# Per-token transposes of keys and values in the mLSTM mixer: VectorE evacuation schedule at the hand-over to the head loop

A Trainium2 kernel in raw Bass, reviewed for correctness before it was run.

## The reference

~~~python
import math
import jax, jax.numpy as jnp
from jax import lax
import numpy as np
D_MODEL = 1024
BATCH = 1
SEQ = 512
DEPTH = 2
DEC_BATCH = 8
DEC_SEQ = 8
PAST_LEN = 2048
PAGE_SIZE = 128
N_MIXERS = 2
N_MLA_LAYERS = (DEPTH + 1) // 2
N_MLSTM_LAYERS = DEPTH // 2
MLA_HEADS = 16
MLA_NOPE = 64
MLA_ROPE = 32
MLA_V = 64
Q_RANK = 384
KV_RANK = 256
MLA_IN = Q_RANK + KV_RANK + MLA_ROPE
MLA_SCALE = (MLA_NOPE + MLA_ROPE) ** -0.5
ROPE_BASE = 10000.0
Q_BLOCK = 128
MLSTM_HEADS = 4
MLSTM_DK = 128
MLSTM_DV = 256
MLSTM_QK = MLSTM_HEADS * MLSTM_DK
MLSTM_HV = MLSTM_HEADS * MLSTM_DV
MLSTM_IN = 2 * MLSTM_QK + 2 * MLSTM_HV + 2 * MLSTM_HEADS
MLSTM_CHUNK = 64
GATE_CAP = 15.0
D_FF = 2816
PLE_DIM = 256
NORM_EPS = 1e-6
kernel_name = 'hybrid_mla_mlstm_macaron_step'
def rmsnorm(x, g):
    x32 = x.astype(jnp.float32)
    y = x32 * lax.rsqrt(jnp.mean(x32 * x32, axis=-1, keepdims=True) + NORM_EPS)
    return (y * g.astype(jnp.float32)).astype(x.dtype)
def swiglu(h, w_in, w_out):
    a, b = jnp.split(h @ w_in, 2, axis=-1)
    return (jax.nn.silu(a) * b) @ w_out
def rope(x, pos):
    half = x.shape[-1] // 2
    inv = ROPE_BASE ** (-jnp.arange(half, dtype=jnp.float32) / half)
    ang = pos.astype(jnp.float32)[:, None] * inv[None, :]
    cos = jnp.cos(ang)[:, None, :]
    sin = jnp.sin(ang)[:, None, :]
    x32 = x.astype(jnp.float32)
    x1, x2 = x32[..., :half], x32[..., half:]
    return jnp.concatenate([x1 * cos - x2 * sin, x1 * sin + x2 * cos], axis=-1).astype(x.dtype)
def mla_project(h, pos, w_in, g_q, g_kv, w_uq):
    z = h @ w_in
    cq = rmsnorm(z[..., :Q_RANK], g_q)
    ckv = rmsnorm(z[..., Q_RANK:Q_RANK + KV_RANK], g_kv)
    kr = rope(z[..., Q_RANK + KV_RANK:][:, :, None, :], pos)[:, :, 0, :]
    q = jnp.einsum('btr,rhd->bthd', cq, w_uq)
    q_nope = q[..., :MLA_NOPE]
    q_rope = rope(q[..., MLA_NOPE:], pos)
    return q_nope, q_rope, ckv, kr
def latent_attend(q_nope, q_rope, ckv, kr, q_pos, k_pos, w_uk):
    q_abs = jnp.einsum('...qhd,rhd->...qhr', q_nope, w_uk)
    s = jnp.einsum('...qhr,...kr->...hqk', q_abs, ckv) + jnp.einsum('...qhd,...kd->...hqk', q_rope, kr)
    s = s.astype(jnp.float32) * MLA_SCALE
    s = jnp.where(k_pos[None, :] <= q_pos[:, None], s, -jnp.inf)
    p = jax.nn.softmax(s, axis=-1).astype(ckv.dtype)
    return jnp.einsum('...hqk,...kr->...qhr', p, ckv)
def mla_attend_prompt(q_nope, q_rope, ckv, kr, w_uk):
    b, t = q_nope.shape[0], q_nope.shape[1]
    qb = math.gcd(Q_BLOCK, t)
    nb = t // qb
    pos = jnp.arange(t)
    def blocks(a):
        return jnp.moveaxis(a.reshape((b, nb, qb) + a.shape[2:]), 1, 0)
    def one(args):
        qn, qr, qp = args
        return latent_attend(qn, qr, ckv, kr, qp, pos, w_uk)
    o = lax.map(one, (blocks(q_nope), blocks(q_rope), pos.reshape(nb, qb)))
    return jnp.moveaxis(o, 0, 1).reshape(b, t, MLA_HEADS, KV_RANK)
def mla_attend_sample(q_nope, q_rope, ckv_new, kr_new, cache_ckv, cache_krope, layer, page_table, w_uk):
    past = page_table.shape[1] * cache_ckv.shape[2]
    t = q_nope.shape[1]
    q_pos = past + jnp.arange(t)
    k_pos = jnp.arange(past + t)
    def one(args):
        pt, qn, qr, cn, kn = args
        ck = cache_ckv[layer, pt].reshape(past, KV_RANK).astype(cn.dtype)
        kk = cache_krope[layer, pt].reshape(past, MLA_ROPE).astype(kn.dtype)
        ck = jnp.concatenate([ck, cn], axis=0)
        kk = jnp.concatenate([kk, kn], axis=0)
        return latent_attend(qn, qr, ck, kk, q_pos, k_pos, w_uk)
    return lax.map(one, (page_table, q_nope, q_rope, ckv_new, kr_new))
def mla_output(o_lat, w_uv, w_out):
    b, t = o_lat.shape[0], o_lat.shape[1]
    v = jnp.einsum('bthr,rhv->bthv', o_lat, w_uv).reshape(b, t, MLA_HEADS * MLA_V)
    return v @ w_out
def mlstm_chunkwise(q, k, v, ig, lf, C0, n0, m0):
    b, t = q.shape[0], q.shape[1]
    L = math.gcd(MLSTM_CHUNK, t)
    nc = t // L
    def chunks(a):
        a = jnp.swapaxes(a, 1, 2)
        a = a.reshape(a.shape[:2] + (nc, L) + a.shape[3:])
        return jnp.moveaxis(a, 2, 0)
    causal = jnp.tril(jnp.ones((L, L), dtype=bool))
    def step(carry, inp):
        C, n, m = carry
        qc, kc, vc, ic, fc = inp
        bcum = jnp.cumsum(fc, axis=-1)
        logD = ic[..., None, :] + bcum[..., :, None] - bcum[..., None, :]
        logD = jnp.where(causal, logD, -jnp.inf)
        m_t = jnp.maximum(bcum + m[..., None], jnp.max(logD, axis=-1))
        decay = jnp.exp(bcum + m[..., None] - m_t)
        S = jnp.einsum('bhtd,bhsd->bhts', qc, kc) * jnp.exp(logD - m_t[..., None])
        num = jnp.einsum('bhts,bhsv->bhtv', S, vc) + decay[..., None] * jnp.einsum('bhtd,bhdv->bhtv', qc, C)
        den = jnp.sum(S, axis=-1) + decay * jnp.einsum('bhtd,bhd->bht', qc, n)
        h = num / jnp.maximum(jnp.abs(den), jnp.exp(-m_t))[..., None]
        m_new = m_t[..., -1]
        w_s = jnp.exp(ic + bcum[..., -1:] - bcum - m_new[..., None])
        carry_decay = jnp.exp(bcum[..., -1] + m - m_new)
        C_new = carry_decay[..., None, None] * C + jnp.einsum('bhs,bhsd,bhsv->bhdv', w_s, kc, vc)
        n_new = carry_decay[..., None] * n + jnp.einsum('bhs,bhsd->bhd', w_s, kc)
        return (C_new, n_new, m_new), h
    (C, n, m), hs = lax.scan(step, (C0, n0, m0), (chunks(q), chunks(k), chunks(v), chunks(ig), chunks(lf)))
    hs = jnp.moveaxis(hs, 0, 2).reshape(b, MLSTM_HEADS, t, MLSTM_DV)
    return jnp.swapaxes(hs, 1, 2), (C, n, m)
def softcap(x):
    return GATE_CAP * jnp.tanh(x / GATE_CAP)
def mlstm_mixer(h, C0, n0, m0, w_in, b_i, b_f, g_head, w_out):
    b, t = h.shape[0], h.shape[1]
    z = h @ w_in
    cuts = [MLSTM_QK, 2 * MLSTM_QK, 2 * MLSTM_QK + MLSTM_HV, 2 * MLSTM_QK + 2 * MLSTM_HV,
            2 * MLSTM_QK + 2 * MLSTM_HV + MLSTM_HEADS]
    q, k, v, o, ig, fg = jnp.split(z.astype(jnp.float32), cuts, axis=-1)
    q = q.reshape(b, t, MLSTM_HEADS, MLSTM_DK) * (MLSTM_DK ** -0.5)
    k = k.reshape(b, t, MLSTM_HEADS, MLSTM_DK)
    v = v.reshape(b, t, MLSTM_HEADS, MLSTM_DV)
    ig = softcap(ig + b_i.astype(jnp.float32))
    lf = jax.nn.log_sigmoid(softcap(fg + b_f.astype(jnp.float32)))
    hh, state = mlstm_chunkwise(q, k, v, ig, lf, C0.astype(jnp.float32), n0.astype(jnp.float32),
                                m0.astype(jnp.float32))
    hh = hh * lax.rsqrt(jnp.mean(hh * hh, axis=-1, keepdims=True) + NORM_EPS)
    hh = hh.reshape(b, t, MLSTM_HV) * g_head.astype(jnp.float32)
    out = (jax.nn.sigmoid(o) * hh).astype(h.dtype)
    return out @ w_out, state
def setup_inputs(seed: int = 0) -> dict:
    key = jax.random.key(seed)
    keys = list(jax.random.split(key, 40))
    def nrm(shape, scale=1.0):
        return jax.random.normal(keys.pop(), shape, jnp.float32) * scale
    def gain(shape):
        return 1.0 + nrm(shape, 0.02)
    n_pages = PAST_LEN // PAGE_SIZE
    n_pool = (5 * DEC_BATCH * n_pages) // 4
    page_table = jax.random.permutation(keys.pop(), n_pool)[:DEC_BATCH * n_pages]
    page_table = page_table.reshape(DEC_BATCH, n_pages).astype(jnp.int32)
    nA, nB = N_MLA_LAYERS, N_MLSTM_LAYERS
    return {
        'x_prompt': nrm((BATCH, SEQ, D_MODEL)),
        'x_sample': nrm((DEC_BATCH, DEC_SEQ, D_MODEL)),
        'cache_ckv': nrm((nA, n_pool, PAGE_SIZE, KV_RANK)),
        'cache_krope': nrm((nA, n_pool, PAGE_SIZE, MLA_ROPE)),
        'state_C': nrm((nB, DEC_BATCH, MLSTM_HEADS, MLSTM_DK, MLSTM_DV), MLSTM_DK ** -0.5),
        'state_n': nrm((nB, DEC_BATCH, MLSTM_HEADS, MLSTM_DK)),
        'state_m': nrm((nB, DEC_BATCH, MLSTM_HEADS)),
        'page_table': page_table,
        'p_prompt': nrm((DEPTH, BATCH, SEQ, PLE_DIM)),
        'p_sample': nrm((DEPTH, DEC_BATCH, DEC_SEQ, PLE_DIM)),
        'g_ffa': gain((DEPTH, D_MODEL)),
        'w_ffa_in': nrm((DEPTH, D_MODEL, 2 * D_FF), D_MODEL ** -0.5),
        'w_ffa_out': nrm((DEPTH, D_FF, D_MODEL), D_FF ** -0.5),
        'g_mix': gain((DEPTH, D_MODEL)),
        'g_ffb': gain((DEPTH, D_MODEL)),
        'w_ffb_in': nrm((DEPTH, D_MODEL, 2 * D_FF), D_MODEL ** -0.5),
        'w_ffb_out': nrm((DEPTH, D_FF, D_MODEL), D_FF ** -0.5),
        'g_ple': gain((DEPTH, D_MODEL)),
        'w_ple_gate': nrm((DEPTH, D_MODEL, D_MODEL), D_MODEL ** -0.5),
        'w_ple_proj': nrm((DEPTH, PLE_DIM, D_MODEL), PLE_DIM ** -0.5),
        'w_mla_in': nrm((nA, D_MODEL, MLA_IN), D_MODEL ** -0.5),
        'g_q_lat': gain((nA, Q_RANK)),
        'g_kv_lat': gain((nA, KV_RANK)),
        'w_uq': nrm((nA, Q_RANK, MLA_HEADS, MLA_NOPE + MLA_ROPE), Q_RANK ** -0.5),
        'w_uk': nrm((nA, KV_RANK, MLA_HEADS, MLA_NOPE), KV_RANK ** -0.5),
        'w_uv': nrm((nA, KV_RANK, MLA_HEADS, MLA_V), KV_RANK ** -0.5),
        'w_mla_out': nrm((nA, MLA_HEADS * MLA_V, D_MODEL), (MLA_HEADS * MLA_V) ** -0.5),
        'w_mlstm_in': nrm((nB, D_MODEL, MLSTM_IN), D_MODEL ** -0.5),
        'b_igate': nrm((nB, MLSTM_HEADS), 0.1),
        'b_fgate': jnp.linspace(3.0, 6.0, MLSTM_HEADS, dtype=jnp.float32)[None, :] + nrm((nB, MLSTM_HEADS), 0.1),
        'g_mlstm_head': gain((nB, MLSTM_HV)),
        'w_mlstm_out': nrm((nB, MLSTM_HV, D_MODEL), MLSTM_HV ** -0.5),
        'g_final': gain((D_MODEL,)),
    }
def reference(x_prompt, x_sample, cache_ckv, cache_krope, state_C, state_n, state_m, page_table,
              p_prompt, p_sample, g_ffa, w_ffa_in, w_ffa_out, g_mix, g_ffb, w_ffb_in, w_ffb_out,
              g_ple, w_ple_gate, w_ple_proj, w_mla_in, g_q_lat, g_kv_lat, w_uq, w_uk, w_uv, w_mla_out,
              w_mlstm_in, b_igate, b_fgate, g_mlstm_head, w_mlstm_out, g_final):
    seq = x_prompt.shape[1]
    dec_seq = x_sample.shape[1]
    past = page_table.shape[1] * cache_ckv.shape[2]
    positions = (jnp.arange(seq), past + jnp.arange(dec_seq))
    xs = [x_prompt, x_sample]
    ps = (p_prompt, p_sample)
    ckv_out, kr_out = ([], []), ([], [])
    C_out, n_out, m_out = ([], []), ([], []), ([], [])
    for i in range(DEPTH):
        j = i // N_MIXERS
        for g in range(2):
            x = xs[g]
            pos = positions[g]
            x = x + 0.5 * swiglu(rmsnorm(x, g_ffa[i]), w_ffa_in[i], w_ffa_out[i])
            h = rmsnorm(x, g_mix[i])
            if i % N_MIXERS == 0:
                q_nope, q_rope, ckv, kr = mla_project(h, pos, w_mla_in[j], g_q_lat[j], g_kv_lat[j], w_uq[j])
                if g == 0:
                    o_lat = mla_attend_prompt(q_nope, q_rope, ckv, kr, w_uk[j])
                else:
                    o_lat = mla_attend_sample(q_nope, q_rope, ckv, kr, cache_ckv, cache_krope, j,
                                              page_table, w_uk[j])
                mix = mla_output(o_lat, w_uv[j], w_mla_out[j])
                ckv_out[g].append(ckv)
                kr_out[g].append(kr)
            else:
                if g == 0:
                    nb = x.shape[0]
                    C0 = jnp.zeros((nb, MLSTM_HEADS, MLSTM_DK, MLSTM_DV), jnp.float32)
                    n0 = jnp.zeros((nb, MLSTM_HEADS, MLSTM_DK), jnp.float32)
                    m0 = jnp.zeros((nb, MLSTM_HEADS), jnp.float32)
                else:
                    C0, n0, m0 = state_C[j], state_n[j], state_m[j]
                mix, (C, n, m) = mlstm_mixer(h, C0, n0, m0, w_mlstm_in[j], b_igate[j], b_fgate[j],
                                             g_mlstm_head[j], w_mlstm_out[j])
                C_out[g].append(C)
                n_out[g].append(n)
                m_out[g].append(m)
            x = x + mix
            x = x + 0.5 * swiglu(rmsnorm(x, g_ffb[i]), w_ffb_in[i], w_ffb_out[i])
            gate = jax.nn.sigmoid(rmsnorm(x, g_ple[i]) @ w_ple_gate[i])
            x = x + gate * (ps[g][i] @ w_ple_proj[i])
            xs[g] = x
    y_prompt = rmsnorm(xs[0], g_final)
    y_sample = rmsnorm(xs[1], g_final)
    return (y_prompt, y_sample,
            jnp.stack(ckv_out[0]), jnp.stack(kr_out[0]), jnp.stack(ckv_out[1]), jnp.stack(kr_out[1]),
            jnp.stack(C_out[0]), jnp.stack(n_out[0]), jnp.stack(m_out[0]),
            jnp.stack(C_out[1]), jnp.stack(n_out[1]), jnp.stack(m_out[1]))
_drawn_inputs = setup_inputs
def setup_inputs(seed=0):
    import zlib
    import numpy as np
    out = dict(_drawn_inputs(seed))
    spreads = {}
    factors = {'g_ffa': 3.191,
     'g_ffb': 4.44,
     'g_ple': 8.0,
     'g_q_lat': 8.0,
     'g_kv_lat': 3.039,
     'g_mlstm_head': 7.4,
     'g_final': 2.873}
    for name, (base, spread) in spreads.items():
        noise = np.random.default_rng([zlib.crc32(name.encode()), seed]).standard_normal(out[name].shape)
        drawn = base * np.exp(spread * noise) if base else spread * noise
        out[name] = __import__('jax').numpy.asarray(drawn.astype(out[name].dtype))
    for name, factor in factors.items():
        out[name] = (out[name] * factor).astype(out[name].dtype)
    return out
~~~

## The kernel before

This version failed with a data race:

~~~text
RaceCondition: Single-core race (core 0)
WRITE(Vt_109) without proper synchronization with prior op WRITE(Vt_109) which is DVE instruction #1158, but this WRITE is only synchronized with DVE instructions through #1154.
Prior Instruction I-6057 : DVE TensorCopy wait:S[kv_t]>=11 out=[dt.float32@Vt_109_set+771:[[5140, 128], [1028, 4], [1, 128]]] in=[dt.float32@ps_set+2048:[[4096, 128], [1, 512]]]  update:S[kv_c]++1
Current Instruction I-6060 : DVE TensorCopy wait:S[kv_t]>=11 out=[dt.float32@Vt_109_set+771:[[5140, 128], [1028, 4], [1, 128]]] in=[dt.float32@ps_set+2048:[[4096, 128], [1, 512]]]  update:S[kv_c]++1
~~~

Parts that the change does not touch are left out, as marked.

~~~python
from contextlib import ExitStack
import numpy as np
import concourse.bass as bass
from concourse import mybir
ACT = mybir.ActivationFunctionType
ALU = mybir.AluOpType
AX = mybir.AxisListType
F32 = mybir.dt.float32
F32R = mybir.dt.float32r
BF16 = mybir.dt.bfloat16
P = 128
D = 1024
NC_D = D // P
FF = 2816
NC_F = FF // P
TP, TS = 512, 64
T = TP + TS
TA = 320
SPANS = (slice(0, TA), slice(TA, T))
NB, TB = 8, 8
NTT = 5
EPS = 1e-6
NH, NOPE, ROPE, VD = 16, 64, 32, 64
QR, KR = 384, 256
PAGE, NPG = 128, 16
SCALE = (NOPE + ROPE) ** -0.5
LH, DK, DV = 4, 128, 256
CAP = 15.0
PD = 256
UNIT = 112
RAW, SPLIT = 4, 2
NEG = -1e30
FF_PARTS = [(0, 6), (6, 12), (12, 17), (17, 22)]
GAINS = ["ffa0", "mix0", "ffb0", "ple0", "ffa1", "mix1", "ffb1", "ple1", "final", "head"]
GCOL = {n: i * NC_D for i, n in enumerate(GAINS)}
GCOL["q"], GCOL["kv"] = 80, 83
NG = 85
C_ID, C_ONE, C_ROPE, C_BLK, C_SEL, C_TRI, C_STRI = 0, 128, 136, 712, 720, 1232, 1360
NCF = 1424
B_ID, B_CAUSAL, B_SAMPLE = 0, 128, 256
NCB = 768
STAGES = [("embed", 8, 8)]
# ... lines 43 to 52 left out
NPANEL = _p
# ... lines 54 to 62 left out
def hybrid_step(nc, ins, outs):
    I = ins
    with ExitStack() as ctx:
        def sem(name):
            return ctx.enter_context(nc.semaphore(name))
# ... lines 68 to 92 left out
        TMP = whole.at
# ... lines 94 to 108 left out
        ps = nc.psum_tensor("ps", [P, 8, 512], F32)
# ... lines 110 to 130 left out
        NORMS = ["ffa0", "mix0", "ffb0", "ple0", "ffa1", "mix1", "ffb1", "ple1", "final"]
        XG = {n: 8 * i for i, n in enumerate(NORMS)}
        AC = {n: 8 * i + (5 if i > 1 else 0) for i, n in enumerate(NORMS)}
# ... lines 134 to 140 left out
        QA = mu.put("QA", [P, 3, NB * TB * NH])
# ... lines 142 to 146 left out
        Q = mu1.put("Q", [P, 2, T])
        mu2 = Region(nc, X0, X1)
        KEYS = NPG * PAGE + TS
        S = mu2.put("S", [P, 2, KEYS + P - TS])
        KT = mu2.put("KT", [P, 2, 3, 512])
# ... lines 152 to 154 left out
        PP = mxx.put("PP", [P, 2, 1280])
        PT = mxx.put("PT", [P, 2, 1280])
        Vp = mxx.put("Vp", [P, 4, P])
        Kp = mxx.put("Kp", [P, 2, TP])
        WT = mxx.put("WT", [P, 2, KR])
# ... lines 160 to 168 left out
        QT = [0, P, 3 * P, 6 * P]
        KO = [0, 4 * P, 7 * P, 9 * P]
# ... lines 171 to 187 left out
        PM, PH, PO = P0["mla_in"], P0["mla_heads"], P0["mla_out"]
# ... lines 189 to 349 left out
        def mla_dves(dve, v, link, rms, added):
# ... lines 351 to 402 left out
            LP = 2 * 3 + 2
# ... lines 404 to 722 left out
        QDW = TS + TB
# ... lines 724 to 729 left out
        SD = (SDa, SDb)
# ... lines 731 to 738 left out
        RB = lt.put("RB", [P, T])
        lt2 = Region(nc, lt.at, whole.end)
        RA, RC, RD = (lt.put(n, [P, T]) for n in ("RA", "RC", "RD"))
        RE = lt.put("RE", [P, 2 * TS + NB])
# ... lines 743 to 747 left out
        SO = [0, 4 * P, 7 * P, 9 * P, 10 * P]
        GP, IP, LO = P0["mlstm_gates"], P0["mlstm_in"], P0["mlstm_out"]
        GT, IT, LT = T0["mlstm_gates"], T0["mlstm_in"], T0["mlstm_out"]
        OP = IP + 16
# ... lines 752 to 764 left out
        def mlstm_loads(sp, load):
            w = I["w_mlstm_in"][0].rearrange("(c p) n -> p c n", p=P)
            G = 2 * LH * DK + 2 * LH * DV
# ... lines 768 to 815 left out
                    pool.wait_ge(l_hi, c + 1)
                    pool.tensor_tensor(gTl[:, c, :], so[:, c, :], gTh[:, c, :].bitcast(F32),
                                       ALU.subtract).then_inc(l_lo, 1)
            for k in range(2, 8):
                lower(LO + k, 0, 8)
        def mlstm_acts(act, upper, root, square, norm):
            upper(GP + 1, 0, 8)
            root(norm, D); norm += 1
            with nc.allow_non_contiguous_dma(reason="biases and stabilisers, a word each"):
                act.dma_start(bg[0:LH, 0:1], I["b_igate"].rearrange("a h -> h a")).then_inc(st_ready, 16)
                act.dma_start(bg[0:LH, 1:2], I["b_fgate"].rearrange("a h -> h a")).then_inc(st_ready, 16)
                act.dma_start(m0[0:LH, :], I["state_m"][0].rearrange("b h -> h b")).then_inc(st_ready, 16)
            act.wait_ge(panel_used, GP)
            act.dma_start(nst0[:, :], I["state_n"][0].rearrange("b h k -> (b h) k")).then_inc(st_ready, 16)
            upper(IP + 1, 0, 8)
            act.wait_ge(g_dve, 1)
            act.activation(RA[0:LH, :], RA[0:LH, :], ACT.Tanh, bias=bg[0:LH, 0:1], scale=1.0 / CAP)
            act.activation(RB[0:LH, :], RB[0:LH, :], ACT.Tanh, bias=bg[0:LH, 1:2], scale=1.0 / CAP).then_inc(g_act, 1)
            act.wait_ge(g_act, 1)
            act.activation(RC[0:LH, :], RB[0:LH, :], ACT.Exp, scale=-CAP).then_inc(g_act, 1)
            upper(IP + 2, 0, 8)
            act.wait_ge(g_dve, 2)
            act.activation(RB[0:LH, :], RD[0:LH, :], ACT.Ln).then_inc(g_act, 1)
            for k in range(2, 11):
                upper(IP + 1 + k, 0, 8)
            act.wait_ge(wc_in, 1)
            act.activation(wC[:, :], wC[:, :], ACT.Exp).then_inc(wc_ex, 1)
            act.activation(eC[:, :], cols[:, 20:40], ACT.Exp, scale=-1.0).then_inc(wc_ex, 1)
            for k in range(11, 18):
                upper(IP + 1 + k, 0, 8)
            def decays(h):
                act.wait_ge(l_gb, h + 1)
                act.activation(dec[:, h % 2, :], ps[:, B1, TS:2 * TS + NB], ACT.Exp).then_inc(l_dec, 1)
                act.wait_ge(l_md, h + 1)
                if h > 1:
                    act.wait_ge(l_num, 5 * (h - 1))
                for s in range(NTT):
                    n = P if s < 4 else TS
                    Dm, bias = SD[h % 2], cols[0:n, 4 * s + h:4 * s + h + 1]
                    ins = act.activation(Dm[0:n, SO[s]:SO[s] + n], Md[0:n, s * P:s * P + n], ACT.Exp, bias=bias, scale=-1.0)
                    if s < 3:
                        ins = act.activation(Dm[:, SO[s] + P:SO[s + 1]], ps[:, B0, (s + 1) * P:TP], ACT.Exp, bias=bias, scale=-1.0)
                    ins.then_inc(l_D, 1)
            def weighted_keys(h):
                if h:
                    act.wait_ge(l_cp, h)
                for s in range(4):
                    ins = act.activation(kw[:, s, :], kt[:, s, h, :], ACT.Copy, scale=wC[:, 4 * s + h:4 * s + h + 1])
                ins.then_inc(l_kw, 1)
            def row_squares(h, j):
                n = P if j < 4 else TS
                act.wait_ge(l_nu, 5 * h + j + 1)
                if 5 * h + j >= 2:
                    act.wait_ge(l_sq, 5 * h + j - 1)
                act.activation(junk[0:n, (5 * h + j) % 2, :], nu[0:n, j, 0:DV], ACT.Square,
                               accum_out=den[0:n, 5 + j:6 + j]).then_inc(l_sq, 1)
            decays(0)
            act.wait_ge(kv_c, 24)
            weighted_keys(0)
            for h in range(LH):
                upper(OP + 2 * h + 3, 0, 8)
                if h:
                    act.wait_ge(l_scaled, h)
                for j in range(4):
                    row_squares(h, j)
                for c in (2 * h, 2 * h + 1):
                    act.wait_ge(tile_taken, IT + 17 + c)
                    act.activation(so[:, c, :], so[:, c, :], ACT.Sigmoid).then_inc(o_sig, 1)
                if h < LH - 1:
                    decays(h + 1)
                row_squares(h, 4)
                if h < LH - 1:
                    upper(OP + 2 * h + 4, 0, 8)
                    weighted_keys(h + 1)
                for c in (0, 1):
                    act.wait_ge(l_out, 4 * h + 2 * c + 2)
                    act.activation(gTh[:, 2 * h + c, :], so[:, 2 * h + c, :], ACT.Copy).then_inc(l_hi, 1)
            for k in range(2, 9):
                upper(LO + k, 0, 8)
            return norm
        def mlstm_dves(dve, v, link, rms, added):
            rms()
            dve.wait_ge(st_ready, 64)
            link(dve.tensor_scalar(bg[0:LH, :], bg[0:LH, :], 1.0 / CAP, None, ALU.mult))
            dve.wait_ge(panel_used, GP + 1)
            link(dve.tensor_tensor(RA[0:LH, :], slot(GT)[0:LH, :], r[0:LH, :], ALU.mult))
            dve.tensor_tensor(RB[0:LH, :], slot(GT)[32:32 + LH, :], r[32:32 + LH, :], ALU.mult).then_inc(tile_taken, 1)
            dve.wait_ge(tile_taken, GT + 1)
            dve.memset(den[:, 0:15], 0.0).then_inc(g_dve, 1)
            L = slice(0, LH)
            rows = lambda t: t[0:LH, 0:TP]
            segs = lambda t: t[0:LH, TP:T].rearrange("h (b t) -> h b t", t=TB)
            link(dve.memset(cols[:, :], 0.0))
            link(dve.memset(m_mul[L, :], 1.0))
            link(dve.memset(m_add[L, :], 0.0))
            link(dve.memset(segs(m_mul)[:, :, 0:1], 0.0))
            link(dve.memset(segs(m_add)[:, :, 0:1], NEG))
            link(dve.memset(Vt[:, :, :, DV:DV + 1], 1.0))
            def evacuate(t):
                dst = (qk[:, 2 * t, :] if t < 4 else qk[:, 2 * t - 7, :] if t < 8 else vT[:, t - 8, :] if t < 16
                       else so[:, t - 16, :])
                s = slot(IT + min(t, 16))
                dve.wait_ge(panel_used, IP + t + 1)
                if t < 4:
                    dve.scalar_tensor_tensor(out=dst, in0=s, scalar=DK ** -0.5, in1=r[:, :],
                                             op0=ALU.mult, op1=ALU.mult).then_inc(tile_taken, 1)
                else:
                    dve.tensor_tensor(dst, s, r[:, :], ALU.mult).then_inc(tile_taken, 1)
            def by_tokens(e):
                b = 4 + 2 * (e % 2)
                dve.wait_ge(kv_t, e + 1)
                src, src_s = ps[:, b, :].rearrange("p (j d) -> p j d", d=P), ps[0:TS, b + 1, 0:P]
                if e < 4:
                    dst, dst_s = kt[:, 0:4, e, :], kt[0:TS, 4, e, :]
                else:
                    h, o = (e - 4) // 2, P * ((e - 4) % 2)
                    dst, dst_s = Vt[:, 0:4, h, o:o + P], Vt[0:TS, 4, h, o:o + P]
                dve.tensor_copy(dst, src).then_inc(kv_c, 1)
                dve.tensor_copy(dst_s, src_s).then_inc(kv_c, 1)
            for t in range(16):
                evacuate(t)
                if t == 0:
                    dve.wait_ge(g_act, 2)
                    dve.tensor_scalar(RD[L, :], RC[L, :], 1.0, None, ALU.add).then_inc(g_dve, 1)
                    dve.wait_ge(g_dve, 2)
                if t == 1:
                    dve.wait_ge(g_act, 3)
                    link(dve.tensor_scalar(RD[L, :], RD[L, :], 1.0, None, ALU.subtract))
                    link(dve.reciprocal(RD[L, :], RD[L, :]))
                if t == 2:
                    link(dve.tensor_tensor(RC[L, :], RC[L, :], RD[L, :], ALU.mult))
                    link(dve.scalar_tensor_tensor(out=RB[L, :], in0=RB[L, :], scalar=-1.0, in1=RC[L, :],
                                                  op0=ALU.mult, op1=ALU.mult))
                    link(dve.tensor_tensor_scan(RC[L, :], m_mul[L, :], RB[L, :], 0.0, ALU.mult, ALU.add))
                if t == 3:
                    link(dve.scalar_tensor_tensor(out=RA[L, :], in0=RA[L, :], scalar=CAP, in1=RC[L, :],
                                                  op0=ALU.mult, op1=ALU.subtract))
                    link(dve.tensor_tensor_scan(RB[L, :], m_add[L, :], RA[L, :], 0.0, ALU.add, ALU.max))
                    mb = m0[0:LH, :].rearrange("h (b a) -> h b a", a=1).to_broadcast([LH, NB, TB])
                    link(dve.tensor_tensor(segs(RB), segs(RB), mb, ALU.max))
                    dve.tensor_tensor(RD[L, :], RC[L, :], RB[L, :], ALU.add).then_inc(m_ready, 1)
                    end = segs(RB)[:, :, TB - 1:TB]
                    link(dve.tensor_copy(RE[L, 0:TS].rearrange("h (b t) -> h b t", t=TB), end.to_broadcast([LH, NB, TB])))
                    link(dve.tensor_tensor(RE[L, TS:2 * TS].rearrange("h (b t) -> h b t", t=TB), mb, segs(RB), ALU.subtract))
                    dve.tensor_tensor(RE[L, 2 * TS:2 * TS + NB].rearrange("h (b a) -> h b a", a=1),
                                      m0[0:LH, :].rearrange("h (b a) -> h b a", a=1), end, ALU.subtract).then_inc(g_dve, 1)
                if t >= 5:
                    by_tokens(t - 5)
                if t == 6:
                    dve.wait_ge(ct2, 1)
                    link(dve.tensor_copy(cols[:, 0:16], ps[:, 5, 256:272]))
                    link(dve.tensor_copy(cols[0:TS, 16:20], ps[0:TS, 5, 272:276]))
                    link(dve.tensor_copy(cols[:, 20:36], ps[:, 5, 276:292]))
                    link(dve.tensor_copy(cols[0:TS, 36:44], ps[0:TS, 5, 292:300]))
                    link(dve.tensor_copy(cols[:, 44:48], ps[:, 5, 300:304]))
                    link(dve.tensor_copy(nT[:, :], ps[:, 5, 320:352]))
                    mt_ = cols[:, 44:48].rearrange("p (a h) -> p a h", a=1).to_broadcast([P, 4, LH])
                    link(dve.memset(wC[:, 16:20], 0.0))
                    link(dve.tensor_tensor(wC[:, 0:16].rearrange("p (s h) -> p s h", h=LH),
                                           cols[:, 0:16].rearrange("p (s h) -> p s h", h=LH), mt_, ALU.subtract))
                    dve.tensor_tensor(wC[0:TS, 16:20], cols[0:TS, 16:20], cols[0:TS, 40:44], ALU.subtract).then_inc(wc_in, 1)
                if t == 12:
                    dve.wait_ge(wc_ex, 2)
                    wm = wC[0:TS, 16:20].rearrange("p (h a) -> p h a", a=1).to_broadcast([TS, LH, NB])
                    bm = cf[0:TS, C_BLK:C_BLK + NB].rearrange("p (a b) -> p a b", a=1).to_broadcast([TS, LH, NB])
                    link(dve.tensor_tensor(Wm[0:TS, :, :], wm, bm, ALU.mult))
            tri = cf[:, C_TRI:C_TRI + P].rearrange("p (a t) -> p a t", a=1).to_broadcast([P, 4, P])
            nTh = lambda h: nT[:, :].rearrange("p (b h) -> p b h", h=LH)[:, :, h:h + 1]
            diag = qdm[:, :].rearrange("p (b w) -> p b w", w=QDW)[:, :, 0:TB]
            def stabilisers(h):
                dve.wait_ge(l_gb, h + 1)
                if h:
                    dve.wait_ge(l_D, NTT * h)
                dve.tensor_tensor(Md[:, 0:TP].rearrange("p (s t) -> p s t", s=4),
                                  ps[:, B0, :].rearrange("p (s t) -> p s t", s=4), tri, ALU.add)
                dve.tensor_tensor(Md[0:TS, TP:T], ps[0:TS, B1, 0:TS], cf[0:TS, C_STRI:C_STRI + TS], ALU.add).then_inc(l_md, 1)
            def weigh(h):
                for s, (bank, o, there) in enumerate([(B2, 0, 1), (B3, 0, 3), (B4, 0, 5), (B4, 256, 5), (B3, 384, 3)]):
                    dve.wait_ge(l_S, NTT * h + there)
                    dve.wait_ge(l_D, NTT * h + s + 1)
                    w, n = (SO[s + 1] - SO[s], P) if s < 4 else (TS, TS)
                    d = SD[h % 2][0:n, SO[s]:SO[s] + w]
                    dve.tensor_tensor(d, ps[0:n, bank, o:o + w], d, ALU.mult).then_inc(l_SD, 1)
            def inputs_of(h):
                dve.wait_ge(l_dec, h + 1)
                link(dve.tensor_tensor(diag, qk[:, 2 * h, TP:T].rearrange("p (b t) -> p b t", t=TB),
                                       dec[:, h % 2, 0:TS].rearrange("p (b t) -> p b t", t=TB), ALU.mult))
                ks = kt[0:TS, 4, h, :].rearrange("p (a d) -> p a d", a=1).to_broadcast([TS, NB, DK])
                ws = Wm[0:TS, h, :].rearrange("p (b a) -> p b a", a=1).to_broadcast([TS, NB, DK])
                link(dve.tensor_tensor(kwb[0:TS, :, :], ks, ws, ALU.mult))
                dve.wait_ge(l_C, 16 * (h + 1))
                dve.tensor_copy(Cb[:, :, DV:DV + 1], nTh(h)).then_inc(l_in, 1)
            def numerators(h, j):
                n = P if j < 4 else TS
                dve.wait_ge(l_num, 5 * h + j + 1)
                dve.tensor_copy(nu[0:n, j, :], ps[0:n, (B5, B1, B5, B1, B5)[j], 0:DV + 1]).then_inc(l_nu, 1)
            def carry(h, b):
                dve.wait_ge(l_cs, NB * h + b + 1)
                dve.scalar_tensor_tensor(out=Cb[:, b, :], in0=Cb[:, b, :], scalar=dec[:, h % 2, TS + b:TS + b + 1],
                                         in1=ps[:, (B2, B3, B4)[b % 3], 0:DV + 1], op0=ALU.mult, op1=ALU.add).then_inc(l_cn, 1)
            by_tokens(10)
            evacuate(16)
            by_tokens(11)
            link(dve.memset(nu[:, 4, :], 0.0))
            link(dve.memset(qdm[:, :], 0.0))
            stabilisers(0)
            evacuate(17)
            weigh(0)
            for h in range(LH):
                for j in range(4):
                    numerators(h, j)
                inputs_of(h)
                if h < LH - 1:
                    evacuate(18 + 2 * h)
                    stabilisers(h + 1)
                numerators(h, 4)
                for b in range(4):
                    carry(h, b)
                if h:
                    dve.wait_ge(l_cost, 16 * h)
                dve.wait_ge(l_cp, h + 1)
                dve.tensor_copy(Co[:, :], ps[:, B5, 0:DV + 1]).then_inc(l_co, 1)
                dve.wait_ge(l_co, 2 * h + 1)
                dve.tensor_copy(nP[:, h:h + 1], Co[:, DV:DV + 1]).then_inc(l_co, 1)
                d = nu[:, :, DV:DV + 1]
                col5 = lambda a: den[:, a:a + 5].rearrange("p (s a) -> p s a", a=1)
                link(dve.scalar_tensor_tensor(out=col5(0), in0=d, scalar=-1.0, in1=d, op0=ALU.mult, op1=ALU.max))
                eh = eC[:, :].rearrange("p (s h) -> p s h", h=LH)[:, :, h:h + 1]
                link(dve.tensor_tensor(col5(0), col5(0), eh, ALU.max))
                link(dve.reciprocal(den[:, 0:5], den[:, 0:5]))
                dve.wait_ge(l_sq, 5 * h + 5)
                link(dve.tensor_tensor(den[:, 5:10], den[:, 5:10], den[:, 0:5], ALU.mult))
                link(dve.tensor_tensor(den[:, 5:10], den[:, 5:10], den[:, 0:5], ALU.mult))
                dve.tensor_scalar(den[:, 5:10], den[:, 5:10], 1.0 / DV, EPS, ALU.mult, ALU.add).then_inc(l_v, 1)
                for b in range(4, NB):
                    carry(h, b)
                dve.wait_ge(l_cn, NB * (h + 1))
                ins = dve.tensor_copy(nTh(h), Cb[:, :, DV:DV + 1])
                if h < LH - 1:
                    link(ins)
                else:
                    ins.then_inc(l_nt, 1)
                dve.wait_ge(l_rs, h + 2)
                link(dve.tensor_tensor(den[:, 0:5], den[:, 0:5], den[:, 10:15], ALU.mult))
                for j in range(NTT):
                    n = P if j < 4 else TS
                    ins = dve.tensor_scalar(nu[0:n, j, 0:DV], nu[0:n, j, 0:DV], den[0:n, j:j + 1], None, ALU.mult)
                ins.then_inc(l_scaled, 1)
                if h < LH - 1:
                    weigh(h + 1)
                dve.wait_ge(o_sig, 2 * h + 2)
                for c in (0, 1):
                    gcol = gn[:, GCOL["head"] + 2 * h + c:GCOL["head"] + 2 * h + c + 1]
                    for part in (0, 1):
                        dve.wait_ge(l_turn, 3 * h + (1, 2, 3, 3)[2 * c + part])
                        src, t = (ps[:, (B5, B1)[c], :], slice(0, TP)) if part == 0 else \
                            (ps[:, B0, c * TS:(c + 1) * TS], slice(TP, T))
                        dve.scalar_tensor_tensor(out=so[:, 2 * h + c, t], in0=src, scalar=gcol, in1=so[:, 2 * h + c, t],
                                                 op0=ALU.mult, op1=ALU.mult).then_inc(l_out, 1)
                if h < LH - 1:
                    evacuate(19 + 2 * h)
            dve.wait_ge(l_nt, 2)
            dve.tensor_copy(nrow[0:LH, :], ps[0:LH, B2, 0:P]).then_inc(l_nc, 1)
            dve.tensor_copy(nst[:, :], ps[0:NB * LH, B2, P:2 * P]).then_inc(l_nc, 1)
            added("mlstm_out", "ffb1")
            dve.wait_ge(l_cost, 16 * LH)
            dve.wait_ge(l_cst, 16 * LH)
            dve.wait_ge(stored, 16 * (2 * NTT + 4))
        def mlstm_pes(pe, v, products, sums, tiles, xgh, xgl):
            mm, tr = nc.tensor.matmul, nc.tensor.transpose
            pe.wait_ge(tile_taken, GT - 1)
            products(GP, 0, 8, xgh, xgl, slot(GT), waits=lambda n: pe.wait_ge(xg_ready, XG["mix1"] + n + 1))
            sums(8)
            def columns():
                pe.wait_ge(g_dve, 3)
                pe.wait_ge(m_ready, 1)
                pe.wait_ge(kv_c, 2)
                for o, src in ((256, RA), (276, RD)):
                    for j in range(NTT):
                        n = P if j < 4 else TS
                        tr(ps[0:n, 5, o + 4 * j:o + 4 * j + 4], src[0:LH, j * P:j * P + n], ident[0:LH, 0:LH])
                tr(ps[0:TS, 5, 296:300], RE[0:LH, 0:TS], ident[0:LH, 0:LH])
                for h in range(LH):
                    mm(ps[:, 5, 300 + h:301 + h], cf[0:LH, C_SEL + h * P:C_SEL + (h + 1) * P], RB[0:LH, TP - 1:TP],
                       start=True, stop=True)
                pe.wait_ge(st_ready, 64)
                tr(ps[:, 5, 320:352], nst0[:, :], ident[0:NB * LH, 0:NB * LH]).then_inc(ct2, 1)
            def by_tokens(e):
                b = 4 + 2 * (e % 2)
                pe.wait_ge(tile_taken, IT + e + 5)
                if e >= 2:
                    pe.wait_ge(kv_c, 2 * e - 2)
                if e == 2:
                    pe.wait_ge(wc_in, 1)
                src = qk[:, 2 * e + 1, :] if e < 4 else vT[:, e - 4, :]
                for j in range(4):
                    tr(ps[:, b, j * P:(j + 1) * P], src[:, j * P:(j + 1) * P], ident)
                tr(ps[0:TS, b + 1, 0:P], src[:, TP:T], ident).then_inc(kv_t, 1)
            def gate_panel(c):
                if c:
                    pe.wait_ge(tile_taken, IT + 16 + c)
                else:
                    pe.wait_ge(tile_taken, IT + 15)
                products(OP + c, 0, 8, xgh, xgl, slot(IT + 16))
            def stabilisers(h):
                if h:
                    pe.wait_ge(l_nu, 5 * (h - 1) + 4)
                    pe.wait_ge(l_out, 4 * (h - 1))
                else:
                    pe.wait_ge(tile_taken, IT + 16)
                sel = cf[0:LH, C_SEL + h * P:C_SEL + (h + 1) * P]
                mm(ps[:, B0, :], sel, RB[0:LH, 0:TP], start=True, stop=True)
                mm(ps[:, B1, 0:TS], sel, RB[0:LH, TP:T], start=True, stop=True)
                mm(ps[:, B1, TS:2 * TS + NB], sel, RE[0:LH, TS:2 * TS + NB], start=True, stop=True).then_inc(l_gb, 1)
            def scores(h):
                q, k = qk[:, 2 * h, :], qk[:, 2 * h + 1, :]
                if h:
                    pe.wait_ge(l_cn, NB * h)
                else:
                    pe.wait_ge(kv_c, 24)
                for s in (0, 1, 4, 2, 3):
                    if s == 4:
                        mm(ps[0:TS, B3, 384:384 + TS], k[:, TP:T], q[:, TP:T], start=True, stop=True).then_inc(l_S, 1)
                        continue
                    bank, o = [(B2, 0), (B3, 0), (B4, 0), (B4, 256)][s]
                    mm(ps[:, bank, o:o + TP - s * P], k[:, s * P:(s + 1) * P], q[:, s * P:TP],
                       start=True, stop=True).then_inc(l_S, 1)
            def numerators(h, j):
                pe.wait_ge(l_SD, NTT * h + j + 1)
                if j >= 2:
                    pe.wait_ge(l_nu, 5 * h + j - 1)
                elif h:
                    pe.wait_ge(l_out, 4 * (h - 1) + (1, 3)[j])
                elif j:
                    pe.wait_ge(l_D, NTT)
                    pe.wait_ge(l_dec, 1)
                w = SD[h % 2]
                for s in range(j + 1):
                    ins = mm(ps[:, (B5, B1, B5, B1)[j], 0:DV + 1], w[:, SO[s] + (j - s) * P:SO[s] + (j - s + 1) * P],
                             Vt[:, s, h, :], start=s == 0, stop=s == j)
                ins.then_inc(l_num, 1)
            def sample_numerators(h):
                pe.wait_ge(l_SD, NTT * (h + 1))
                pe.wait_ge(l_in, h + 1)
                pe.wait_ge(l_nu, 5 * h + 3)
                out = ps[0:TS, B5, 0:DV + 1]
                mm(out, SD[h % 2][0:TS, 1280:1280 + TS], Vt[0:TS, 4, h, :], start=True, stop=False)
                for b in range(NB):
                    ins = mm(out, qdm[:, b * TS:(b + 1) * TS], Cb[:, b, :], start=False, stop=b == NB - 1)
                ins.then_inc(l_num, 1)
            def states(h, b):
                if b >= 3:
                    pe.wait_ge(l_cn, NB * h + b - 2)
                mm(ps[:, (B2, B3, B4)[b % 3], 0:DV + 1], kwb[0:TS, b, :], Vt[0:TS, 4, h, :], start=True, stop=True).then_inc(l_cs, 1)
            def prompt_state(h):
                pe.wait_ge(l_kw, h + 1)
                pe.wait_ge(l_nu, 5 * h + 5)
                for s in range(4):
                    ins = mm(ps[:, B5, 0:DV + 1], kw[:, s, :], Vt[:, s, h, :], start=s == 0, stop=s == 3)
                ins.then_inc(l_cp, 1)
            def by_channels(h):
                pe.wait_ge(l_scaled, h + 1)
                pe.wait_ge(l_co, 2 * h + 1)
                if h < LH - 1:
                    pe.wait_ge(l_D, NTT * (h + 2))
                    pe.wait_ge(l_dec, h + 2)
                for c in (0, 1):
                    for j in range(4):
                        ins = tr(ps[:, (B5, B1)[c], j * P:(j + 1) * P], nu[:, j, c * P:(c + 1) * P], ident)
                    ins.then_inc(l_turn, 1)
                    if c == 0:
                        for d in (0, 1):
                            ins = tr(ps[:, B0, d * TS:(d + 1) * TS], nu[0:TS, 4, d * P:(d + 1) * P], ident[0:TS, 0:TS])
                        ins.then_inc(l_turn, 1)
            for t in range(16):
                pe.wait_ge(tile_taken, IT + t - 1)
                products(IP + t, 0, 8, xgh, xgl, slot(IT + t))
                if t >= 5:
                    by_tokens(t - 5)
                if t == 6:
                    columns()
            gate_panel(0)
            by_tokens(11)
            stabilisers(0)
            gate_panel(1)
            scores(0)
            for h in range(LH):
                for j in range(4):
                    numerators(h, j)
                if h < LH - 1:
                    gate_panel(2 * h + 2)
                    stabilisers(h + 1)
                sample_numerators(h)
                for b in range(4):
                    states(h, b)
                prompt_state(h)
                for b in range(4, NB):
                    states(h, b)
                if h < LH - 1:
                    scores(h + 1)
                by_channels(h)
# ... lines 1217 to 1703 left out
_INS = ['x_prompt', 'x_sample', 'cache_ckv', 'cache_krope', 'state_C', 'state_n', 'state_m', 'page_table',
        'p_prompt', 'p_sample', 'w_ffa_in', 'w_ffa_out', 'w_ffb_in', 'w_ffb_out', 'w_ple_gate', 'w_ple_proj',
        'w_mla_in', 'w_uq', 'w_uk', 'w_uv', 'w_mla_out', 'w_mlstm_in', 'b_igate', 'b_fgate', 'w_mlstm_out']
_OUTS = [("y_prompt", (1, 512, 1024)), ("y_sample", (8, 8, 1024)), ("ckv_prompt", (1, 1, 512, 256)),
# ... lines 1708 to 1710 left out
_PAST = 2048
def constants():
# ... lines 1713 to 1717 left out
    pos = np.concatenate([np.arange(TP), np.tile(_PAST + np.arange(TB), NB)]).astype(np.float32)
# ... lines 1719 to 1749 left out
def kernel(**inputs):
# ... lines 1751 to 1754 left out
    for name, a in layout(inputs).items():
        arrays[f"in_{name}"] = a
        ins[name] = nc.dram_tensor(f"in_{name}", a.shape, mybir.dt.from_np(a.dtype), kind="ExternalInput").ap()
    for name, shape in _OUTS:
        outs[name] = nc.dram_tensor(f"out_{name}", shape, F32, kind="ExternalOutput").ap()
# ... lines 1760 to 1763 left out
~~~

## The change

The mLSTM mixer projects 16 tiles of q, k and v. TensorE turns the twelve key and value tiles token-major, and VectorE copies each one out of PSUM into `kt` or `Vt`. The turns run five tiles behind the projections, so eleven of them fall inside the 16-tile loop and only the twelfth is left for afterwards. The change brings VectorE's tail into line with TensorE's: one `by_tokens(11)` after `evacuate(16)`, then the head loop.

~~~diff
--- before.py
+++ after.py
@@ -1012,9 +1012,8 @@
             def carry(h, b):
                 dve.wait_ge(l_cs, NB * h + b + 1)
                 dve.scalar_tensor_tensor(out=Cb[:, b, :], in0=Cb[:, b, :], scalar=dec[:, h % 2, TS + b:TS + b + 1],
                                          in1=ps[:, (B2, B3, B4)[b % 3], 0:DV + 1], op0=ALU.mult, op1=ALU.add).then_inc(l_cn, 1)
-            by_tokens(10)
             evacuate(16)
             by_tokens(11)
             link(dve.memset(nu[:, 4, :], 0.0))
             link(dve.memset(qdm[:, :], 0.0))
~~~

## The check

The check is the build for the chip, then a run in the instruction-level simulator with its race detector on. The run must end, and the outputs must be finite and agree with the reference within bounds. The ways it can end:

A. it passes
B. a data race: two accesses to the same memory (SBUF, PSUM or DRAM) that nothing orders, a PSUM bank conflict among them
C. a semaphore race: a wait that different increments can meet, or an increment or clear that is not ordered with a wait and can change what the wait sees
D. deadlock or hang: instructions wait on each other for ever, whether the build finds the cycle, the simulator stops, or the run times out
E. NaN or inf turns up in an output or on the way
F. wrong values: finite, but they differ from the reference by more than the check allows
G. a read of memory that was never written or still holds another tile's data, or an access out of bounds
H. the build refuses the kernel: no space, an operand or instruction that the hardware rules do not allow, or a check of the builder such as low-precision accumulation
I. the chip stops the program with an error

## The review, before the run

**The reported race.** In VectorE's loop `if t >= 5: by_tokens(t - 5)` runs for t = 5..15, so e = 0..10. The deleted line ran e = 10 a second time. Both copies waited on `kv_t >= 11` and wrote the same `Vt` bytes, which matches the message. TensorE has the same loop and then only `by_tokens(11)`. Both engines now run e = 0..11 once.

**Counts.** `kv_t` gets 12 increments, and the last wait is `e + 1` = 12. `kv_c` gets 2 × 12 = 24. `scores(0)` and `weighted_keys(0)` wait for exactly 24, so both are reachable and mean that every copy is done. With the duplicate, 24 was reached before `by_tokens(11)` had finished.

**Banks 4–7.** `by_tokens(e)` on TensorE waits `kv_c >= 2*e - 2`, which is the evacuation of e − 2 in the same bank pair. For e = 11 that is 20. `columns()` uses bank 5 after `kv_c >= 2`, and e = 2 waits for `wc_in` before reusing it. The source of e is evacuated at t = e + 4, matching `IT + e + 5`.

**Deadlock at the hand-over.**
- `evacuate(16)` needs `gate_panel(0)`, which waits for `tile_taken >= IT + 15`.
- TensorE's `by_tokens(11)` needs evacuation 15 and `kv_c >= 20`, both earlier on VectorE.
- `gate_panel(1)` needs `IT + 17`, given by `evacuate(16)`, and `evacuate(17)` follows it.
- ScalarE converts panels through OP + 2 before `decays(0)`. No cycle appears.

**Head loop, which the failed run had not reached.**
- B0/B1: `stabilisers(h)` waits `l_nu >= 5*(h-1)+4` and `l_out >= 4*(h-1)`. `by_channels` waits `l_D >= 5*(h+2)` and `l_dec >= h+2`. Safe.
- B5: numerators, sample numerators, prompt state and turns are separated by `l_nu`, `l_co >= 2h+1` and `l_out >= 4*(h-1)+1`. Safe.
- B2–B4: `scores(h)` waits `l_cn >= 8h`, `states` waits `8h + b - 2`, and `l_SD` precedes the first states. The `there` values 1, 3, 5, 5, 3 match the issue order 0, 1, 4, 2, 3, so VectorE never reads a bank TensorE is still writing.
- `l_turn` waits 1, 2, 3, 3 match the three increments per head.
- `SD`, `dec` and `Md`: reuse is covered by `l_num >= 5*(h-1)`, by `l_out` through `l_gb`, and by `l_D >= 5h`.
- `qdm`, `kwb`: rewritten after VectorE has seen `l_num` and `l_cs` of the previous head.
- `nu`, `den`: the read of column DV is ordered through `l_cp`, whose producer waits `l_nu >= 5h+5`. ScalarE's next squares wait `l_scaled`.
- Gate tiles: evacuations 16..23 match panels 0..7 if the hidden code issues `gate_panel(2*h+3)` after `by_channels`.

**Uninitialised reads.** `nu[:, 4, :]`, `cols` and `den` are cleared, so rows 64–127 of the sample column stay finite: |0| against exp(−0) = 1.

**Numerics.** `exp(RA_s − RB_t)` is the reference's `exp(logD − m_t)`. `eC` is exp(−m_t), and the scan resets per sample segment. Removing the duplicate changes no value.

**Least trust.** The overlays deserve it: `lt2 = Region(nc, lt.at, whole.end)` lies over RA, RC, RD and RE, while `stabilisers` reads RE for every head. What `lt2` holds, the stores from RD, GpSimd's `l_rs` (awaited at `h + 2`) and the `Cb` loads and stores are in omitted lines. The previous run stopped before most of them were exercised.

A 0.74, B 0.10, C 0.02, D 0.05, E 0.01, F 0.05, G 0.01, H 0.01, I 0.01.

Forecast: A

## The result

The version failed with a data race.

~~~text
PsumBankConflict: PSUM bank conflict (core 0): DVE READ(ps) and the earlier Activation READ(ps) both use PSUM bank 1, partitions 0-31, and nothing orders them: the earlier instruction is Activation instruction #679 and engine DVE is only synchronized with Activation instructions through #676. Two engines may not access one 2048-byte PSUM bank within the same 32-partition quadrant at the same time, reads included and whether or not their bytes overlap (here partitions 0-127 on Activation and 0-63 on DVE): the bank is one single-ported RAM per partition and the hardware does not arbitrate. On trn2 the NEFF runs to completion and NRT reports TRAINIUM_NC_ERROR_TYPE_PSUM_COLLISION (NRT_EXEC_COMPLETED_WITH_ERR, code 1004), a colliding read can return corrupted data and a colliding Activation or DVE write is mostly dropped; measured for every pairing of a PE write, an Activation read or write and a DVE read or write in one block, clean across quadrants and across banks. Order the two with a semaphore wait, or put them on different banks. (neuron-cc's scheduler fences such pairs, in a pass concourse does not run; Tile serializes the accesses to each PSUM bank.)
Prior Instruction I-4044 : ACT Activation wait:S[l_gb]>=1 out=[dt.float32@dec_138_set:[[144, 128], [1, 72]]] in=[dt.float32@ps_set+576:[[4096, 128], [1, 72]], 0, 1, 0] func=ActivationFunctionType.Exp  update:S[l_dec]++1
Current Instruction I-6070 : DVE TensorTensor out=[dt.float32@Md_137_set+512:[[576, 64], [1, 64]]] in=[dt.float32@ps_set+512:[[4096, 64], [1, 64]], dt.float32@cf_56_set+1360:[[1424, 64], [1, 64]]] op=AluOpType.add  update:S[l_md]++1
~~~

## The repair

A later version passed the same check. Against the failing version:

~~~diff
--- before.py
+++ after.py
@@ -838,21 +838,20 @@
             act.activation(RB[0:LH, :], RD[0:LH, :], ACT.Ln).then_inc(g_act, 1)
             for k in range(2, 11):
                 upper(IP + 1 + k, 0, 8)
             act.wait_ge(wc_in, 1)
             act.activation(wC[:, :], wC[:, :], ACT.Exp).then_inc(wc_ex, 1)
             act.activation(eC[:, :], cols[:, 20:40], ACT.Exp, scale=-1.0).then_inc(wc_ex, 1)
             for k in range(11, 18):
                 upper(IP + 1 + k, 0, 8)
             def decays(h):
-                act.wait_ge(l_gb, h + 1)
+                act.wait_ge(l_md, h + 1)
                 act.activation(dec[:, h % 2, :], ps[:, B1, TS:2 * TS + NB], ACT.Exp).then_inc(l_dec, 1)
-                act.wait_ge(l_md, h + 1)
                 if h > 1:
                     act.wait_ge(l_num, 5 * (h - 1))
                 for s in range(NTT):
                     n = P if s < 4 else TS
                     Dm, bias = SD[h % 2], cols[0:n, 4 * s + h:4 * s + h + 1]
                     ins = act.activation(Dm[0:n, SO[s]:SO[s] + n], Md[0:n, s * P:s * P + n], ACT.Exp, bias=bias, scale=-1.0)
                     if s < 3:
                         ins = act.activation(Dm[:, SO[s] + P:SO[s + 1]], ps[:, B0, (s + 1) * P:TP], ACT.Exp, bias=bias, scale=-1.0)
                     ins.then_inc(l_D, 1)
~~~

## Why

**The fault.** For each head, TensorE's `stabilisers(h)` writes three products: one into bank B0, and two into bank B1 at columns `0:TS` and `TS:2 * TS + NB`. It then raises `l_gb` once. Two engines take that one signal as leave to read.

- VectorE, in its `stabilisers(h)`: `dve.wait_ge(l_gb, h + 1)`, an addition that reads `ps[:, B0, :]`, then one that reads `ps[0:TS, B1, 0:TS]` and raises `l_md`.
- ScalarE, in `decays(h)`: `act.wait_ge(l_gb, h + 1)`, then an Exp that reads `ps[:, B1, TS:2 * TS + NB]` and raises `l_dec`. Only after that comes `act.wait_ge(l_md, h + 1)`.

Both read bank B1, and neither waits for the other first. Their columns are disjoint, 0..63 against 64..135, but the conflict rule counts the bank and the 32-partition quadrant. ScalarE reads all 128 partitions and VectorE reads 64, so two quadrants are shared.

**The message.** The ScalarE input is at `ps_set+576`, which is 512 + 64: bank 1, column `TS`, 72 columns wide. The VectorE input is at `ps_set+512`: bank 1, column 0. The wait `S[l_gb]>=1` on the ScalarE line is `h + 1` for h = 0. The VectorE read must also belong to h = 0. At h = 1 VectorE would first wait `l_D >= 5`, which ScalarE raises only after that Exp. At h = 0 the guard `if h:` skips the `l_D` wait, so nothing orders the pair.

Later heads have the same gap. Before `stabilisers(h + 1)` VectorE has seen `l_dec >= h + 1` and `l_D >= 5 * (h + 1)`, which cover `decays(h)` and not the read of `decays(h + 1)`.

**The deleted line.** The second `by_tokens(10)` caused the earlier race on `Vt`, and removing it was right. It has no part in this fault. The change touches neither `decays` nor `stabilisers`, so the same waits stood in the version before. There the run stopped at the `Vt` write, which comes before `stabilisers(0)` in VectorE's order.

**The repair.** The line that cures is `act.wait_ge(l_md, h + 1)` placed above the B1 Exp. `l_md` is raised by VectorE's own B1 read, so ScalarE starts only when that read has completed. The wait is `h + 1` on every trip, so all four heads are covered. This orders the accesses; it does not merely quiet the checker.

Dropping `act.wait_ge(l_gb, h + 1)` is not part of the cure. VectorE raises `l_md` only after passing its own `l_gb >= h + 1`, so TensorE's writes are still ordered before ScalarE's read. No cycle follows: VectorE's `stabilisers(h)` waits for `l_gb` and, for h > 0, `l_D >= 5h`, never for `l_dec` of its own head. The first `l_dec` wait for that head is in `inputs_of(h)`, later in VectorE's order. The repaired version passed.

**Not settled.** The printed lines do not show which ScalarE instruction is #676, nor whether the two reads would overlap in time in a given run.

## On a chip

Yes, when the two reads overlap in time. The Trainium skill's PSUM page reports that a ScalarE read against a VectorE read in one bank and quadrant raised the collision error in every measured execute with overlapping streams, even at disjoint columns, and that colliding readers mostly got wrong data. Whether these two short reads would meet in a given run is not shown, but no line keeps them apart.

## The review in hindsight

The step that went wrong is "B0/B1: `stabilisers(h)` waits `l_nu >= 5*(h-1)+4` and `l_out >= 4*(h-1)`. `by_channels` waits `l_D >= 5*(h+2)` and `l_dec >= h+2`. Safe." All four of those waits are on TensorE. They limit when TensorE may overwrite the banks. They do not order against each other the two engines that read the banks between those writes, and the review did not compare the readers with each other.

Listing who reads B1 after `l_gb` would have shown it: `ps[0:TS, B1, 0:TS]` in VectorE's `stabilisers` and `ps[:, B1, TS:2 * TS + NB]` in ScalarE's `decays`, each behind `wait_ge(l_gb, h + 1)`. The order inside `decays` was also a sign, since `act.wait_ge(l_md, h + 1)` stood one line too late to cover the B1 read, although it did cover the B0 reads. The line on "`SD`, `dec` and `Md`" is right about the SBUF buffers of that hand-over, but it does not look at the bank.

The review was right that the head loop had not been reached by the failed run, and right about the counts after the deletion. It then put its least trust in the overlays, while the conflicting lines were all visible.

## What to carry to other kernels

For each PSUM bank, list every reader as well as every writer, and ask what orders each pair of engines within a 32-partition quadrant; reads of disjoint columns by two engines still collide when they overlap in time. A semaphore that releases two engines at once orders both after the producer and neither against the other. When a repair clears a first race, the code behind it may not have been checked by the earlier run, so review it as new.
